# A change to a kernel

A Trainium2 kernel in Tile. Each change is traced through the code before it is run; then its result is given, and at the end why.

## The inputs

From the reference program:

~~~python
D_MODEL = 1024
BATCH = 1
SEQ = 256
DEPTH = 2
GRID_W = 64
CTX_LEN = 256
N_MIXERS = 3
EPS = 1e-6
ROPE_BASE = 10000.0
Q_BLOCK = 128
N_MOD = 6
MLA_HEADS = 8
MLA_NOPE = 128
MLA_ROPE = 64
MLA_V = 128
MLA_Q_RANK = 384
MLA_KV_RANK = 256
HG_HEADS = 8
HG_DK = D_MODEL // HG_HEADS
HG_DV = D_MODEL // HG_HEADS
HG_CHUNK = 64
DF_HEADS = 8
DF_DQK = D_MODEL // (2 * DF_HEADS)
DF_DV = 2 * DF_DQK
D_FF = -(-(8 * D_MODEL) // (3 * 256)) * 256
N_MLA = (DEPTH + N_MIXERS - 1) // N_MIXERS
N_HG = (DEPTH + N_MIXERS - 2) // N_MIXERS
N_DF = DEPTH // N_MIXERS
A_HEADS = 8
A_KV_HEADS = 2
A_GROUP = A_HEADS // A_KV_HEADS
A_HEAD_DIM = 64
A_WIDTH = A_HEADS * A_HEAD_DIM
A_KV_WIDTH = A_KV_HEADS * A_HEAD_DIM
A_SCALE = A_HEAD_DIM ** -0.5
ROPE_THETA = 10000.0
ROPE_FREQS = A_HEAD_DIM // 4
B_GROUPS = 4
B_WIDTH = D_MODEL // 2
B_GROUP_DIM = B_WIDTH // B_GROUPS
POOL_WINDOWS = (2, 4, 8, 16)
EVEN_IN = A_WIDTH + 2 * A_KV_WIDTH + B_WIDTH
EVEN_OUT = A_WIDTH + B_WIDTH
C_HEADS = 16
def setup_inputs(seed=0):
    out = dict(first_inputs(seed))
    for name, value in second_inputs(seed + 1).items():
        if name != "x":
            out[name + "_2"] = value
    return out
def setup_inputs(seed=0):
    import zlib
    import numpy as np
    out = dict(_drawn_inputs(seed))
    spreads = {}
    factors = {'norm1_w': 4.713,
     'norm2_w': 5.658,
     'mla_q_norm_w': 8.0,
     'mla_kv_norm_w': 8.0,
     'mla_qn_w': 8.0,
     'mla_qr_w': 8.0,
     'mla_kn_w': 8.0,
     'mla_kr_w': 8.0,
     'hg_o_norm_w': 25.567,
     'a_q_gain_2': 64.0,
     'a_k_gain_2': 63.711,
     'na_rel_bias_2': 27.593,
     'moe_b_group_2': 64.0,
     'moe_b_expert_2': 58.384,
     'ctx_2': 4.573,
     'c_ctx_2': 5.497,
     'ada_b_2': 8.0,
     'norm_mix_g_2': 6.349,
     'norm_ffn_g_2': 8.0,
     'pool_w_2': 4.028,
     'pool_scale_2': 8.0,
     'odd_w_in_2': 3.927,
     'odd_w_out_2': 3.906,
     'moe_w_group_2': 6.681,
     'moe_w_expert_2': 6.608,
     'moe_w1_2': 6.276,
     'moe_w3_2': 5.834,
     'moe_w2_2': 5.814}
    for name, (base, spread) in spreads.items():
        noise = np.random.default_rng([zlib.crc32(name.encode()), seed]).standard_normal(out[name].shape)
        drawn = base * np.exp(spread * noise) if base else spread * noise
        out[name] = jnp.asarray(drawn.astype(out[name].dtype))
    for name, factor in factors.items():
        out[name] = (out[name] * factor).astype(out[name].dtype)
    return out
~~~

## The kernel

This version passes the check below. Parts that the changes do not touch are left out, as marked.

~~~python
import math
from contextlib import ExitStack, contextmanager
import numpy as np
import concourse.bass as bass
import concourse.tile as tile
from concourse import mybir
F32 = mybir.dt.float32
F32R = mybir.dt.float32r
I32 = mybir.dt.int32
AF = mybir.ActivationFunctionType
ALU = mybir.AluOpType
AX = mybir.AxisListType
PSUM = bass.MemoryType.PSUM
P = 128
D = 1024
NC = 8
T = 512
S = 256
# ... lines 19 to 22 left out
class Columns:
    def __init__(self):
        self.at, self.parts, self.n = {}, [], 0
    def add(self, name, a):
        a = a.reshape(P, -1)
        self.at[name] = (self.n, a.shape[1])
        self.parts.append(a)
        self.n += a.shape[1]
    def joined(self):
        return np.ascontiguousarray(np.concatenate(self.parts, axis=1))
# ... lines 33 to 42 left out
def consts():
# ... lines 44 to 86 left out
    c.add("slot", (np.arange(16)[None] * P + np.arange(P)[:, None]).astype(f))
# ... lines 88 to 117 left out
def smalls(i):
# ... lines 119 to 129 left out
    c.add("kr", two(i["mla_kr_w"][0]))
# ... lines 131 to 138 left out
    c.add("lb", i["hg_lb_logits"].reshape(2, 2, NC, P).transpose(3, 0, 1, 2))
    c.add("cc", np.stack([i["c"][0], i["c_ctx"], i["c_2"][0], i["c_ctx_2"]]).reshape(4, NC, P).transpose(2, 0, 1))
    return c
def feat(x):
    n = x.shape[0]
    return x.T.reshape(NC, P, n).transpose(1, 0, 2)
def layout(i):
# ... lines 146 to 166 left out
    for l in range(2):
        w1 = i["ffn_w1"][l].reshape(NC, P, 22, P)
        w3 = i["ffn_w3"][l].reshape(NC, P, 22, P)
        a[f"ffn13_{l}"] = np.ascontiguousarray(np.stack([w1, w3], 3).transpose(2, 1, 0, 3, 4).reshape(22, P, 2048))
        for g, u in enumerate(pack_ffn2(i["ffn_w2"][l])):
            a[f"ffn2_{l}_{g}"] = u
# ... lines 173 to 195 left out
    a["router"] = np.ascontiguousarray(w.reshape(2, NC, P, 64).transpose(0, 2, 1, 3).reshape(2, P, NC * 64))
    for n in ("w1", "w3"):
        w = i[f"moe_{n}_2"].reshape(2, 32, 2, 4, P, 512).transpose(0, 1, 2, 4, 3, 5)
        a[f"moe_{n}"] = np.ascontiguousarray(w.reshape(2, 32, 2, P, 2048))
# ... lines 200 to 202 left out
class Net:
    def __init__(self, tc, I, out, cat, sat, ctx):
        self.tc, self.nc, self.I, self.out = tc, tc.nc, I, out
# ... lines 206 to 209 left out
        self.ring = pool("ring", 2 * self.RING)
# ... lines 211 to 217 left out
    @contextmanager
    def dense(self, name, ck=45):
        tc = self.tc
        with tc.tile_pool(name=f"ck{name}", bufs=ck) as self.ck:
            with tc.tile_pool(name=f"w{name}", bufs=2) as self.wpool:
                yield
    @contextmanager
    def experts(self, name, ck, ring2):
        tc = self.tc
        with tc.tile_pool(name=f"ck{name}", bufs=ck) as self.ck:
            with tc.tile_pool(name=f"ring{name}", bufs=2 * ring2) as self.ring2:
                with tc.tile_pool(name=f"r{name}", bufs=1) as self.rpool:
                    yield
    def c(self, name):
        g, (o, n) = self.cat[name]
        return self.cst[g][:, o : o + n]
    def s(self, name):
        o, n = self.sat[name]
        return self.sml[:, o : o + n]
    def chunk(self, dt=F32, shape=(P, 512), name="ck"):
        return self.ck.tile(list(shape), dt, tag="ck", name=name)
    def small(self, n=1, name="st"):
        w = 8 if n <= 8 else n
        return self.sm.tile([P, w], F32, tag=f"st{w}", name=name, bufs=16 if w == 8 else 1)[:, :n]
    def row(self):
        return self.cpool.tile([P, 512], F32, tag="rs", name="rs", bufs=2)
    def ps(self, name="ps"):
        return self.psum.tile([P, 512], F32, tag="ps", name=name)
    def raw(self, key, pool=None):
        if key in self.ready:
            return self.ready.pop(key)
        ap = self.I[key[0]][key[1:]] if len(key) > 1 else self.I[key[0]]
        n = ap.shape[-1]
        parts = []
        for i in range(0, n, 1024):
            w = min(n - i, 1024)
            t = (pool or self.ring).tile([P, 1024], F32, tag="raw", name="raw")
            self.nc.sync.dma_start(t[:, :w], ap[..., i : i + w])
            parts.append(t)
        return lambda lo, hi: parts[lo // 1024][:, lo % 1024 : lo % 1024 + hi - lo]
    def fetch(self, keys, pool=None):
        for k in keys:
            self.ready[k] = self.raw(k, pool)
    def split_w(self, key):
        if key in self.cut:
            return self.cut.pop(key)
        n = self.I[key[0]].shape[-1]
        r = self.raw(key)
        eng = self.nc.gpsimd if self.pool_cuts > 0 else self.nc.vector
        self.pool_cuts -= 1
        h = self.wpool.tile([P, 2048], F32R, tag="wh", name="wh")[:, :n]
        l = self.wpool.tile([P, 2048], F32R, tag="wl", name="wl")[:, :n]
        for i in range(0, n, 1024):
            c, rc = slice(i, min(i + 1024, n)), r(i, min(i + 1024, n))
# ... lines 272 to 277 stand in the diff
                if next(self.background[0], self) is self:
                    self.background.pop(0)
    def need(self, key, bank):
        while len(self.mods[key]) <= bank or self.half_done[key]:
            self.tick()
    def later(self, n, fn):
        self.due.append([n, fn])
    def together(self, fns):
        todo = fns[:]
        fns.clear()
        self.later(1, lambda: [f() for f in todo])
    def step(self):
        for d in self.due:
            d[0] -= 1
        for d in [d for d in self.due if d[0] <= 0]:
            self.due.remove(d)
            d[1]()
        if self.side and next(self.side[0], self) is self:
            self.side.pop(0)
    def flush(self):
        while self.due:
            self.due.pop(0)[1]()
    def finish_side(self, ticks=0):
        while self.side:
            if next(self.side[0], self) is self:
                self.side.pop(0)
            self.tick(ticks)
    def pair(self, pool=None):
        if pool:
            t = pool.tile([P, 1024], F32R, tag="raw", name="hl")
            return t[:, :512], t[:, 512:]
        return self.chunk(F32R, name="h"), self.chunk(F32R, name="l")
    def split(self, src, n=512, eng=None, pool=None):
        h, l = self.pair(pool)
        self.nc.scalar.copy(h[:, :n], src)
        (eng or self.nc.vector).tensor_tensor(l[:, :n], src, h[:, :n].bitcast(F32), op=ALU.subtract)
# ... lines 314 to 319 left out
    def linear(self, keys, kc, mc, acts, sl, consume, first=0, then=None):
        n = sl.stop - sl.start
        for u, key in enumerate(keys):
# ... lines 323 to 329 left out
            for m0 in range(0, mc, w):
                pss = [self.ps() for _ in range(w)]
# ... lines 332 to 341 left out
                for _ in range(w):
                    self.step()
                for m in range(m0, m0 + w):
                    consume(first + u * mc + m, pss[m - m0])
# ... lines 346 to 393 left out
    def rsqrt(self, src, ninv, n):
# ... lines 395 to 402 left out
        for _ in range(3):
# ... lines 404 to 419 left out
    def modulated(self, mod, normw, m_shift, m_scale, segs, sl, r=None, pool=None):
        nc = self.nc
        V, ACT, G = nc.vector, nc.scalar, nc.gpsimd
        n = sl.stop - sl.start
        A = self.mod_scale(mod, normw, m_scale)
        if r is None:
            r = self.full_rstd([self.X[:, k, sl] for k in range(NC)], n)
        out, ts = [], {}
        for k in (2, 5, 7):
            t = ts[k] = self.chunk(name="t")
            G.tensor_tensor(t[:, :n], self.X[:, k, sl], r, op=ALU.mult)
        for k in range(NC):
            x = self.X[:, k, sl]
            cols = [(cs, A[:, row * 8 + k : row * 8 + k + 1], self.m(mod, m_shift, row)[:, k : k + 1]) for cs, row in segs]
            if k in ts:
# ... lines 435 to 437 left out
                out.append(self.split(t[:, :n], n, G, pool))
                continue
# ... lines 440 to 463 left out
    def load_consts(self):
        nc, I = self.nc, self.I
# ... lines 466 to 472 left out
        self.X = self.cpool.tile([P, NC, T], F32, name="X")
# ... lines 474 to 479 left out
        self.cs = self.dpool.tile([P, 2, NC, 32], F32, name="cs")
# ... lines 481 to 489 left out
    def ada(self, blk, l, bias, banks=range(3)):
        nc = self.nc
        name = "ada1" if blk == 0 else "ada2"
        for n in banks:
# ... lines 494 to 497 left out
            for k in range(NC):
                r = self.raw((name, l, slice(k * P, (k + 1) * P), slice(n * 2048, (n + 1) * 2048)))
                for j in range(4):
                    nc.tensor.matmul(
# ... lines 502 to 505 left out
                        stop=k == NC - 1,
                    )
                if k < NC - 1:
                    yield
# ... lines 510 to 523 left out
            yield
# ... lines 525 to 528 left out
    def sum_row(self, ps, j, r, sq, start, stop, half=False, n=512):
        w = self.c("halfcol" if half else "onecol")[:, 31 - r : 63 - r]
# ... lines 531 to 573 left out
        held = []
# ... lines 575 to 597 left out
    def mla(self, a, mod, segs, sl):
        nc, I = self.nc, self.I
# ... lines 600 to 602 left out
        def take(k, ps):
# ... lines 604 to 608 left out
            elif k == 2:
# ... lines 610 to 629 left out
        def kr_go():
            scaled(raws[2], self.s("kr"), self.spread(RQ, 1, 0))
            self.rope(raws[2])
            KR.extend(self.split(raws[2][:]))
# ... lines 634 to 649 left out
        def take(k, ps):
# ... lines 651 to 656 left out
            else:
                sums.append(lambda: self.sum_row(s_q2, k - 8, 2, sq, False, True, half=True))
# ... lines 659 to 720 left out
    def token_pieces(self, key, kc, acts, nh, width, out, then=None):
# ... lines 722 to 727 left out
        at = 0
        for t in range(4):
            ts = slice(t * P, (t + 1) * P)
            row = []
            for n in range(nh):
# ... lines 733 to 750 left out
                yield at % per == 0
# ... lines 752 to 757 left out
    def ffn(self, l, a, mod, segs, sl, then):
        nc, I = self.nc, self.I
        n = sl.stop - sl.start
        for g, (h0, nh) in enumerate(HID):
            U, held = [], []
            def take(k, ps):
# ... lines 764 to 766 left out
                p1 = held.pop()
# ... lines 768 to 776 left out
            self.linear(
                [(f"ffn13_{l}", h0 + u) for u in range(nh)], 8, 2, a, asl, take, then=(f"ffn2_{l}_{g}", 0)
            )
            self.linear(
                [(f"ffn2_{l}_{g}", u) for u in range(4)],
# ... lines 782 to 802 left out
    def hg_chain(self, hp, q, fc, kc, fl, kl, V, O, sums, mk, zero):
# ... lines 804 to 820 left out
        qt, kt = q, self.chunk(name="kt")
        nc.vector.tensor_tensor(kt[:], Kf[:], Kb[:], op=ALU.add)
        nc.vector.tensor_tensor(Qf[:], q[:], Tf[:], op=ALU.mult)
        nc.vector.tensor_tensor(Qb[:], q[:], Tb[:], op=ALU.mult)
        yield
        att, far = self.chunk(name="att"), self.chunk(name="far")
        mul = lambda e, o, i: e.tensor_tensor(o, o, i, op=ALU.mult)
        for lev in range(9):
            nqt, nkt = qt, kt
            if lev < 8:
                h = 1 << lev
                blk = lambda t: t[:].rearrange("p (b s h) -> p b s h", s=2, h=h)
                nqt, nkt = self.chunk(name="qt"), self.chunk(name="kt")
# ... lines 834 to 850 left out
            for k in range(2):
                for t in range(2):
                    s_ = 1 - t if lev == 8 else t
                    nc.tensor.matmul(
                        ps[:, (2 * k + t) * P : (2 * k + t + 1) * P],
                        kt[:, k * S + s_ * P : k * S + (s_ + 1) * P],
# ... lines 857 to 862 left out
            elif lev < 8:
# ... lines 864 to 870 left out
            qt, kt = nqt, nkt
# ... lines 872 to 880 left out
            elif lev == 1:
# ... lines 882 to 894 left out
            yield
# ... lines 896 to 909 left out
        yield
# ... lines 911 to 914 left out
    def hgrn_(self, a, mod, hpool):
        nc, I = self.nc, self.I
# ... lines 917 to 922 left out
        O, G = [], []
        sums = self.psum.tile([P, 512], F32, tag="ps", name="osum")
        for hp in range(4):
# ... lines 926 to 928 left out
            fc, kc, fl, kl = ([self.chunk(name=nm) for _ in range(2)] for nm in ("fc", "kc", "fl", "kl"))
# ... lines 930 to 934 left out
            def take_z(d):
                def take(k, ps):
# ... lines 937 to 939 left out
                    ft, kt = self.chunk(name="f"), self.chunk(name="k")
                    nc.scalar.activation(ft[:], ps[:], AF.Sigmoid)
                    nc.scalar.activation(kt[:], ps[:], AF.Sigmoid, scale=-1.0)
                    nc.vector.tensor_scalar(fl[d][:, ks], ft[:, S:], o_, l_, op0=ALU.mult, op1=ALU.add)
                    nc.vector.tensor_scalar(kl[d][:, ks], kt[:, S:], o_, None, op0=ALU.mult)
                    nc.vector.tensor_scalar(fc[d][:, ks], ft[:, :S], o_, l_, op0=ALU.mult, op1=ALU.add)
                    nc.vector.tensor_scalar(kc[d][:, ks], kt[:, :S], o_, None, op0=ALU.mult)
# ... lines 947 to 952 left out
            G.append(g)
# ... lines 954 to 959 left out
        for hp in range(4):
            rb = self.spread(R, hp, 0)
            ot = O[hp]
            nc.vector.scalar_tensor_tensor(ot[:], ot[:], self.s("on"), rb[:], op0=ALU.mult, op1=ALU.mult)
            nc.gpsimd.tensor_tensor(ot[:], ot[:], G[hp][:], op=ALU.mult)
# ... lines 965 to 978 left out
    def even(self, a, mod, segs, sl, start):
        nc, I = self.nc, self.I
        cnt = [self.chunk(name="cnt") for _ in range(2)]
# ... lines 982 to 985 left out
        def take(k, ps):
# ... lines 987 to 1004 left out
            if k == 4:
                sq = self.square(ps[:])
                K.append(t)
                def norm():
                    self.sum_row(sums, 0, 0, sq, True, True, half=True)
# ... lines 1010 to 1016 left out
            elif k == 5:
                def turn():
                    tp = self.ps("vt")
                    for c in range(4):
                        nc.tensor.transpose(tp[:, c * P : (c + 1) * P], t[:, c * P : (c + 1) * P], self.c("ident"))
                    v = self.chunk(name="ev")
                    nc.scalar.copy(v[:], tp[:])
                    V.append(v)
                self.later(1, turn)
# ... lines 1026 to 1060 left out
        self.linear([("ev_in", u) for u in (3, 4)], 8, 2, a, sl, take, first=6, then=("ev_in", 2))
        self.linear([("ev_in", 2)], 8, 2, a, sl, take, first=4, then=("ev_in", 0))
        self.linear([("ev_in", u) for u in (0, 1)], 8, 2, a, sl, take)
        while first := [d for d in self.due if d[1].__name__ == "go"]:
            self.due.remove(first[0])
            first[0][1]()
# ... lines 1067 to 1108 left out
    def odd(self, a, mod, early, start):
        nc, I = self.nc, self.I
# ... lines 1111 to 1120 left out
        V = [[] for _ in range(4)]
        vkeys = [("od_in", 8 + u) for u in range(4)]
        V[0] = self.token_major(vkeys[0], 8, a, 1, 256)
        def values():
            for u in range(1, 4):
                yield from self.token_pieces(vkeys[u], 8, a, 1, 256, V[u], vkeys[u + 1] if u < 3 else None)
# ... lines 1127 to 1138 left out
                    hs = slice(64 * hh, 64 * hh + 64)
                    def scores(c=c, qc=qc, hh=hh, hs=hs):
                        if qc == 0:
                            bias(c + 1, hh)
                        ps = self.ps("sc")
                        q = self.X[hs, c, qc * P : (qc + 1) * P]
                        nc.tensor.matmul(ps[:], q, K[c][hs, :], start=True, stop=True)
                        nc.vector.tensor_tensor(
                            ps[:, S:T], ps[:, S:T], cur[c, hh][:, qc * S : (qc + 1) * S], op=ALU.add
                        )
                        return ps
                    def apply(pt, c=c, qc=qc, hh=hh, hs=hs):
                        if qc == 0 and hh == 0:
                            cur["o"] = self.ps("o")
                        o = cur["o"]
                        v0 = (c % 2) * P + 64 * hh
                        for kc in range(4):
                            nc.tensor.matmul(
                                o[hs, qc * P : (qc + 1) * P],
                                V[c // 2][kc][0][:, v0 : v0 + 64],
                                pt[:, kc * P : (kc + 1) * P],
                                start=kc == 0,
                                stop=kc == 3,
                            )
                        if qc == 1 and hh == 1:
                            A.append(self.split(o[:, :S], S))
                    units.append((scores, T, 1.0, apply))
        self.attend(units)
        self.finish_side()
        self.fetch(early[:-1], self.early)
        segs = [(slice(0, S), 0)]
        key = early[-1]
        cols = self.X[:, :, 0:S]
        nc.sync.dma_start(cols, I[key[0]][key[1:]].rearrange("p (a b) -> p a b", a=NC))
        self.ready[key] = lambda lo, hi: cols[:, lo // S : hi // S, :]
# ... lines 1174 to 1184 stand in the diff
        TC = n // P
        G = 2 if n == T else 4
        cap = P // G
        NG = 32 // G
        order = self.expert_keys(l, G)
        whole = n < T
        hh, hl = [None] * (2 * TC), [None] * (2 * TC)
        hot_ins = []
        A, y, L = entry.A, entry.y, entry.L
        V, ACT = nc.vector, nc.scalar
        row_of = [row for t in range(TC) for cs, row in segs if cs.start <= t * P < cs.stop]
        ident = self.c("ident")
        dg, sb = {}, {}
        for half in range(2):
            for _, row in segs:
                d = dg[row, half] = self.chunk(name="dg")
                nc.gpsimd.tensor_tensor(
                    d[:].rearrange("p (k e) -> p k e", k=4),
                    ident.unsqueeze(1).broadcast_to([P, 4, P]),
                    A[:, row * 8 + half * 4 : row * 8 + half * 4 + 4].unsqueeze(2).broadcast_to([P, 4, P]),
                    op=ALU.mult,
                )
        def turn(half):
            for _, row in segs:
                ps = self.ps("sb")
                shift = self.m(mod, 3, row)
                for c in range(4):
                    k = half * 4 + c
                    nc.tensor.matmul(
                        ps[:, c * P : (c + 1) * P], shift[:, k : k + 1].broadcast_to([P, P]), ident, start=True, stop=True
                    )
                sb[row] = self.chunk(name="sb")
                ACT.copy(sb[row][:], ps[:])
            for t in range(TC):
                tp = self.ps("htp")
                row = row_of[t]
                for c in range(4):
                    x = self.X[:, half * 4 + c, sl.start + t * P : sl.start + (t + 1) * P]
                    nc.tensor.matmul(
                        tp[:, c * P : (c + 1) * P], x, dg[row, half][:, c * P : (c + 1) * P], start=True, stop=True
                    )
                x = self.chunk(name="tx")
                if half == 0 and t < 3:
                    ACT.activation(x[:], tp[:], AF.Copy, scale=y[:, t : t + 1])
                    nc.gpsimd.tensor_tensor(x[:], x[:], sb[row][:], op=ALU.add)
                else:
                    with tc.issue_after(hot_ins[-1] if half else both_ins[-1]):
                        V.scalar_tensor_tensor(x[:], tp[:], y[:, t : t + 1], sb[row][:], op0=ALU.mult, op1=ALU.add)
                if whole:
                    hh[2 * t + half] = x
                    continue
                h = self.chunk(F32R, name="th")
                lo = self.chunk(F32R, name="tl")
                ACT.copy(h[:], x[:])
                nc.gpsimd.tensor_tensor(lo[:], x[:], h[:].bitcast(F32), op=ALU.subtract)
                hh[2 * t + half], hl[2 * t + half] = h, lo
# ... lines 1241 to 1243 left out
        def R(*shape):
            cnt[0] += 1
            return rp.tile([P, *shape], F32, name=f"r{l}_{cnt[0]}")
# ... lines 1247 to 1273 left out
        both_ins.append(V.tensor_tensor(both[:, :TC], oh1[:], oh2[:], op=ALU.add).ins)
        turn(0)
# ... lines 1276 to 1310 left out
        def keys(lo):
            out = []
            for i in range(2):
# ... lines 1314 to 1316 left out
                V.tensor_scalar(b_[:], k[:], float(cap), None, op0=ALU.is_lt)
                V.tensor_tensor(a_[:], a_[:], b_[:], op=ALU.mult)
                V.scalar_tensor_tensor(k[:], ek[i][:], float(cap), k[:], op0=ALU.mult, op1=ALU.add)
# ... lines 1320 to 1323 left out
        def key_rows(kt, tile):
            kr = []
            for i in range(2):
                ps = rows(kt[i][:])
                t = tile()
                nc.scalar.copy(t[:, :n], ps[:, :n])
                kr.append(t)
            return kr
        def gather(kt, base, width):
            ks = []
            for i in range(2):
                k = self.sm.tile([P, 8], F32, tag="ks", name="ks", bufs=4)
                V.tensor_scalar(k[:, :TC], kt[i][:], base, None, op0=ALU.subtract)
                ks.append(k)
            iota = self.c("iota")[:, :width]
            hot = []
            for t in range(TC):
                if t % 2 == 0:
                    hot.append(self.chunk(F32 if whole else F32R, name="hot"))
                d = hot[-1][:, (t % 2) * 256 : (t % 2) * 256 + width]
                e = self.chunk(name="hot1")
                V.tensor_scalar(e[:, :width], iota, ks[0][:, t : t + 1], None, op0=ALU.is_equal)
                last = V.scalar_tensor_tensor(d, iota, ks[1][:, t : t + 1], e[:, :width], op0=ALU.is_equal, op1=ALU.add)
                hot_ins.append(last.ins)
            xe = []
            per = 512 // width
            def get(i):
                while len(xe) <= i:
                    ps = self.ps("ga")
                    for j in range(per):
                        k = len(xe) + j
                        o = ps[:, j * width : (j + 1) * width]
                        fs = slice((k % 4) * P, (k % 4 + 1) * P)
                        for t in range(TC):
                            d = hot[t // 2][:, (t % 2) * 256 : (t % 2) * 256 + width]
                            parts = [x[2 * t + k // 4] for x in ((hh,) if whole else (hh, hl))]
                            for part in parts:
                                begin, end = t == 0 and part is parts[0], t == TC - 1 and part is parts[-1]
                                nc.tensor.matmul(o, part[:, fs], d, start=begin, stop=end)
                    x = self.chunk(name="xe")
                    nc.scalar.copy(x[:], ps[:])
                    for j in range(per):
# ... lines 1366 to 1372 stand in the diff
                for half in range(2):
                    ws = [weights(name, x, half) for x in range(G)]
                    for c in range(4):
                        k = half * 4 + c
# ... lines 1377 to 1383 stand in the diff
                                start=k == 0,
                                stop=k == NC - 1,
                            )
                hid.append(ps)
# ... lines 1388 to 1393 stand in the diff
            ut = self.chunk(name="ut")
            ACT.copy(ut[:], tp[:])
            if not wr:
                kr += key_rows(kt, row_tile)
                weight_rows()
            hot = self.chunk(F32R, name="chot")
            e = self.chunk(name="c1")
            V.tensor_scalar(e[:, :n], kr[0][:, :n], slot, None, op0=ALU.is_equal)
            V.scalar_tensor_tensor(hot[:, :n], kr[1][:, :n], slot, e[:, :n], op0=ALU.is_equal, op1=ALU.add)
            ww = []
            for i in range(2):
                s_ = self.small(1)
                V.scalar_tensor_tensor(
                    e[:, :n], kr[i][:, :n], slot, wr[i][:], op0=ALU.is_equal, op1=ALU.mult, accum_out=s_
                )
                ww.append(s_)
            sw = self.small(1)
            V.tensor_tensor(sw, ww[0], ww[1], op=ALU.add)
            ys = [self.ps("y") for _ in range(2)]
            for half in range(2):
                ws = [weights("w2", x, half) for x in range(G)]
                for c in range(2):
                    hc = half * 2 + c
                    for nh in range(2):
                        wc = [w(2 * c + nh) for w in ws]
                        for x in range(G):
                            nc.tensor.matmul(
                                ys[nh][x * cap : (x + 1) * cap, :],
                                ut[:, hc * P + x * cap : hc * P + (x + 1) * cap],
                                wc[x],
                                start=hc == 0,
                                stop=hc == 3,
                            )
            yo = []
            for nh in range(2):
                yh, yl = self.chunk(F32R, name="yh"), self.chunk(F32R, name="yl")
# ... lines 1430 to 1433 left out
        def combine(parts, spread=()):
            for k in range(NC):
                ps = self.ps("comb")
                fs = slice((k % 4) * P, (k % 4 + 1) * P)
                for i, (yo, hot) in enumerate(parts):
                    nc.tensor.matmul(ps[:, :n], yo[k // 4][0][:, fs], hot[:, :n], start=i == 0, stop=False)
                    nc.tensor.matmul(ps[:, :n], yo[k // 4][1][:, fs], hot[:, :n], start=False, stop=i == len(parts) - 1)
                self.gated_add(k, ps, mod, 5, segs, sl, k in spread)
        kt, kr = keys(0.0), []
        nxt = [0]
        rings = [self.ring] * self.RING + [self.ring2] * (self.ring2.bufs // 2)
        extra = int(self.early is not None)
        if self.early:
            rings = [self.early] * (self.early.bufs // 2) + rings
        def static(g):
            def get(nm, x, half):
                i = nxt[0]
                key = (f"moe_{nm}", l, g * G + x, half)
                assert order[i] == key
                nxt[0] += 1
                t = self.raw(key, rings[(i - extra) % len(rings)])
                return lambda c: t(c * 512, (c + 1) * 512)
            return get
        wa, wb = R(TC), R(TC)
        def choice_weights():
            V.tensor_reduce(most[:], pp[:, TC * 32 : (TC + 1) * 32], axis=AX.X, op=ALU.max)
            ge, gw = R(TC, 4), R(TC)
            V.tensor_tensor(ge[:], gl, bc(gm[:], 4), op=ALU.subtract)
            ACT.activation(ge[:], ge[:], AF.Exp)
            V.tensor_reduce(gw[:], ge[:], axis=AX.X, op=ALU.add)
            V.reciprocal(gw[:], gw[:])
            V.tensor_tensor(wb[:], m2[:], m1[:], op=ALU.subtract)
            ACT.activation(wb[:], wb[:], AF.Exp)
            V.tensor_scalar(wa[:], wb[:], 1.0, None, op0=ALU.add)
            V.reciprocal(wa[:], wa[:])
            V.tensor_tensor(wa[:], wa[:], gw[:], op=ALU.mult)
            V.tensor_tensor(wb[:], wb[:], wa[:], op=ALU.mult)
        wr = []
        free = [r[:, i : i + n] for r in (self.row(), self.row()) for i in range(0, T, n)]
        def row_tile():
            return free.pop(0) if free else rp.tile([P, n], F32, name="row", bufs=2)
        def weight_rows():
            for w in (wa, wb):
                ps = rows(w[:])
                t = row_tile()
                nc.scalar.copy(t[:], ps[:, :n])
                wr.append(t)
        def overflow():
            mc_, rn = most, self.sm.tile([P, 1], I32, tag="rn", name="rn", bufs=1)
            rounds = R(n // cap if n // cap > 1 else 1)
            nr = n // cap - 1
            edges = self.c("iota")[:, 0:nr]
            V.tensor_scalar(rounds[:, 0:nr], edges, float(cap), float(cap), op0=ALU.mult, op1=ALU.add)
            V.tensor_scalar(rounds[:, 0:nr], rounds[:, 0:nr], mc_[:], None, op0=ALU.is_lt)
            V.tensor_reduce(mc_[:], rounds[:, 0:nr], axis=AX.X, op=ALU.add)
            V.tensor_copy(rn[:], mc_[:])
            r = nc.values_load(
                rn[0:1, 0:1], min_val=0, max_val=nr, skip_runtime_bounds_check_because="a count of nr comparisons"
            )
            lo_t = self.small(1, name="lo")
            sl_t = self.small(1, name="sl")
            b_t = self.small(1, name="b")
            V.memset(lo_t[:], float(cap))
            views = {nm: I[f"moe_{nm}"][l].rearrange("(g x) h p f -> g x h p f", x=G) for nm in ("w1", "w3", "w2")}
            with tc.For_i(0, r, 1):
                kt = keys(lo_t[:])
                kr = key_rows(kt, lambda: free.pop(0) if free else self.chunk(name="kr"))
                V.tensor_copy(sl_t[:], self.c("slot")[:, 0:1])
                V.memset(b_t[:], 0.0)
                with tc.For_i(0, NG, 1) as gi:
                    def dyn(nm, x, half):
                        def quarter(c):
                            t = self.chunk(name="ov")
                            src = views[nm][bass.ds(gi, 1), x, half, :, c * 512 : (c + 1) * 512]
                            nc.sync.dma_start(t[:], src.rearrange("a p f -> (a p) f"))
# ... lines 1509 to 1537 stand in the diff
        whole = [(slice(0, S), 1), (slice(S, T), 0)]
        latent = [(slice(0, S), 0)]
        al, lat = slice(0, T), slice(S, T)
        m0, m1, n0, n1 = (self.mods[k] for k in ((0, 0), (0, 1), (1, 0), (1, 1)))
        with self.dense("a"):
            r = self.full_rstd([self.X[:, k, :] for k in range(NC)], T)
            for _ in self.ada(0, 0, "ab1_0", (0,)):
                pass
            a = self.modulated(m0, "norm1_0", 0, 1, whole, al, r=r)
            self.background += [
                self.ada(0, 0, "ab1_0", (1, 2)),
                self.ada(0, 1, "ab1_1"),
            ]
            self.mla(a, m0, whole, al)
            self.fill = 5
            a = self.modulated(m0, "norm2_0", 3, 4, whole, al)
            self.ffn(0, a, m0, whole, al, ("hg_in", 1))
            self.pace = 0
            self.need((0, 1), 2)
            self.background += [self.ada(1, 0, "ab2_0"), self.ada(1, 1, "ab2_1")]
            self.fill = 3
            a = self.modulated(m1, "norm1_1", 0, 1, whole, al)
            nc.gpsimd.dma_start(self.X[:, :, 0:S], I["ctx2"])
            self.hgrn(a, m1)
            a = self.modulated(m1, "norm2_1", 3, 4, latent, lat)
            self.ffn(1, a, m1, latent, lat, ("ev_in", 3))
            a = self.modulated(n0, "nmix_0", 0, 1, whole, al)
            self.need((1, 0), 0)
            self.pace = 1
            entry = self.even(a, n0, whole, al, lambda: Entry(self, 0, n0, "nffn_0", whole, al))
            self.pace = 0
            self.need((1, 1), 2)
            self.fill = 0
# ... lines 1571 to 1577 stand in the diff
            with self.dense("b", 28):
                self.pool_cuts = 2
                a = self.modulated(n1, "nmix_1", 0, 1, whole, al, r, self.early)
                entry = self.odd(
                    a, n1, self.expert_keys(1, 4)[: self.EARLY + 1], lambda: Entry(self, 1, n1, "nffn_1", latent, lat)
                )
                self.fetch(self.expert_keys(1, 4)[self.EARLY + 1 : self.EARLY + 1 + self.RING])
                entry.finish()
            with self.experts("1", 12, 7):
                self.moe(1, entry, n1, latent, lat, [])
                r = self.full_rstd([self.X[:, k, lat] for k in range(NC)], S, (1, 3, 5, 7))
                ts = [self.chunk(name="fin") for k in range(NC // 2)]
                out = [ts[k // 2][:, (k % 2) * S : (k % 2 + 1) * S] for k in range(NC)]
                for k in range(NC):
                    nc.scalar.mul(out[k], self.X[:, k, lat], self.s("fin")[:, k : k + 1])
                for j in range(NC // 2):
                    for k in (2 * j, 2 * j + 1):
                        eng = nc.gpsimd if k in (3, 5, 7) else nc.vector
                        eng.tensor_tensor(out[k], out[k], r, op=ALU.mult)
                    nc.sync.dma_start(self.out[:, 2 * j : 2 * j + 2, :], ts[j][:].rearrange("p (a b) -> p a b", a=2))
class Entry:
    def __init__(self, net, l, mod, normw, segs, sl):
        self.net, self.segs, self.sl = net, segs, sl
        nc = net.nc
        self.n = sl.stop - sl.start
        self.A = A = net.mod_scale(mod, normw, 4)
        rw = net.chunk(name="rw")
        nc.sync.dma_start(rw[:], net.I["router"][l])
        self.rw = {}
        self.cb = net.sm.tile([P, 2, 36], F32, tag="cb", name="cb", bufs=1)
        rv = rw[:].rearrange("p (k e) -> p k e", k=NC)
        for _, row in segs:
            col = lambda t: t.unsqueeze(2).broadcast_to([P, NC, 64])
            w = self.rw[row] = net.chunk(name="rws")
            nc.vector.tensor_tensor(w[:].rearrange("p (k e) -> p k e", k=NC), rv, col(A[:, row * 8 : row * 8 + 8]), op=ALU.mult)
            w = net.chunk(name="rwb")
            nc.gpsimd.tensor_tensor(w[:].rearrange("p (k e) -> p k e", k=NC), rv, col(net.m(mod, 3, row)), op=ALU.mult)
            nc.vector.tensor_reduce(
                self.cb[:, row], w[:].rearrange("p (k e) -> p e k", k=NC)[:, 0:36], axis=AX.X, op=ALU.add
            )
        def add_up():
            ps = net.ps("cb")
            for _, row in segs:
# ... lines 1621 to 1625 left out
    def chunks(self, ks):
        net, nc, n = self.net, self.net.nc, self.n
        if self.s1 is None:
            self.s1, self.lg = net.ps("s1"), {row: net.ps("lg") for _, row in self.segs}
# ... lines 1630 to 1632 left out
        for i in range(0, len(ks), 2):
            for cs, row in self.segs:
                for k in ks[i : i + 2]:
                    j = 64 * (k % 2)
                    nc.tensor.matmul(
# ... lines 1638 to 1641 left out
                        stop=k >= NC - 2,
                    )
        for k, sq in zip(ks, sqs):
            j = 32 * (k % 4)
            nc.tensor.matmul(
                self.s1[j : j + 32, :n], net.c("ones")[:, :32], sq[:, :n], start=k < 4, stop=k >= 4
            )
    def finish(self):
        net, nc, n = self.net, self.net.nc, self.n
        TC = n // P
        e, lg = net.row(), net.row()
        nc.scalar.copy(e[:, :n], self.s1[:, :n])
        for cs, row in self.segs:
            nc.vector.tensor_copy(lg[:, cs], self.lg[row][:, cs])
        s2 = net.ps("s2")
        for t in range(TC):
            nc.tensor.matmul(
                s2[:, t : t + 1], e[:, t * P : (t + 1) * P], net.c("ones4")[:, 0:1], start=True, stop=True
            )
        tp = net.ps("lgt")
        for t in range(TC):
            nc.tensor.matmul(
                tp[:, t * 36 : (t + 1) * 36], lg[:, t * P : (t + 1) * P], net.c("fold"), start=True, stop=True
            )
        self.y = net.rsqrt(s2[:, :TC], 1.0 / D, TC)
        self.L = net.sm.tile([P, 4, 36], F32, tag="L", name="L", bufs=1)[:, :TC]
        for t in range(TC):
            row = next(row for cs, row in self.segs if cs.start <= t * P < cs.stop)
            nc.vector.scalar_tensor_tensor(
                self.L[:, t],
                tp[:, t * 36 : (t + 1) * 36],
                self.y[:, t : t + 1],
                self.cb[:, row],
                op0=ALU.mult,
                op1=ALU.add,
            )
def kernel(**inputs):
# ... lines 1679 to 1685 stand in the diff
    }
    out = nc.dram_tensor("out_0_dram", (P, NC, S), F32, kind="ExternalOutput").ap()
    with tile.TileContext(nc) as tc, ExitStack() as ctx:
        Net(tc, I, out, cat, sat, ctx).run()
    r = run_bass_kernel_spmd(nc, [{f"in_{k}_dram": v for k, v in arrays.items()}], core_ids=[0])
    o = r.results[0]["out_0_dram"]
    return np.ascontiguousarray(o.transpose(1, 0, 2).reshape(D, S).T)[None]
~~~

## The check

Each version is built for the chip and then run in the instruction-level simulator with its race detector on. The run must end, and the outputs must be finite and agree with the reference within bounds. A version can fail by a data race, a semaphore race, a deadlock, NaN or inf, wrong values, a read of memory that it has not written, or a refusal by the build. The simulator fills memory that was never written with NaN and refuses most reads of bytes that still belong to an earlier tile. Tile gives a tile its slot at its first write; tiles of one tag take their slots in the order in which the code first writes them, while other ready work may be reordered; a deadlock over slots is found when the kernel is built. The race detector takes semaphore waits and drains, with what follows from them, as order. Queue order serves between TensorE's matmuls and transposes, except in the row-tile case below; on another engine it does not order a compute instruction's write after an earlier compute instruction's read, whatever the distance. It also counts as data races, when nothing orders them, two engines on one PSUM bank and 32-partition quadrant, reads included; two matmuls from different row tiles of one tiling mode into one bank and quadrant; and two Pool instructions in which different Q7 cores both read or both write the same 16 partitions, the cores being counted from each operand's start partition. A wait on an engine's compute instruction covers its earlier compute instructions. Most reads of SBUF or PSUM bytes last written under another tensor's name are refused, padding included.

## Change 1, to the kernel above

~~~diff
--- before.py
+++ after.py
@@ -272,6 +272,14 @@
             self.nc.scalar.copy(h[:, c], rc)
             eng.tensor_tensor(l[:, c], rc, h[:, c].bitcast(F32), op=ALU.subtract)
         return h, l
+    @contextmanager
+    def behind(self, ins):
+        bb = self.nc.cur_bb
+        if not any(i is ins for i in bb.bb.instructions):
+            yield
+            return
+        with self.tc.issue_after(ins):
+            yield
     def tick(self, n=1):
         for _ in range(n):
             if self.background:
@@ -1174,11 +1182,19 @@
         return self.last(start(), "od_out", A, slice(0, S), mod, segs, lat)
     def expert_keys(self, l, G):
         out = []
-        for g in range(32 // G):
-            for name in ("w1", "w3", "w2"):
+        def add(g, names):
+            for name in names:
                 for half in range(2):
-                    out += [(f"moe_{name}", l, g * G + x, half) for x in range(G)]
+                    out.extend((f"moe_{name}", l, g * G + x, half) for x in range(G))
+        n, lag = 32 // G, self.lag(G)
+        for g in range(n + lag):
+            if g < n:
+                add(g, ("w1", "w3"))
+            if g >= lag:
+                add(g - lag, ("w2",))
         return out
+    def lag(self, G):
+        return 1 if G == 2 else 0
     def moe(self, l, entry, mod, segs, sl, after):
         nc, I, tc = self.nc, self.I, self.tc
         n = sl.stop - sl.start
@@ -1366,7 +1382,7 @@
                         xe.append(x[:, j * width : (j + 1) * width])
                 return xe[i]
             return get
-        def group(xe, off, weights, slot, kr):
+        def first(xe, off, weights):
             hid = []
             for name in ("w1", "w3"):
                 ps = self.ps(name)
@@ -1377,7 +1393,7 @@
                         wc = [w(c) for w in ws]
                         xk = xe(k)
                         for x in range(G):
-                            nc.tensor.matmul(
+                            end = nc.tensor.matmul(
                                 ps[x * cap : (x + 1) * cap, :],
                                 xk[:, off + x * cap : off + (x + 1) * cap],
                                 wc[x],
@@ -1388,6 +1404,8 @@
             u = self.chunk(name="u")
             ACT.activation(u[:], hid[0][:], AF.Silu)
             V.tensor_tensor(u[:], u[:], hid[1][:], op=ALU.mult)
+            return u, end.ins
+        def second(u, weights, slot, kr):
             tp = self.ps("utp")
             for c in range(4):
                 nc.tensor.transpose(tp[:, c * P : (c + 1) * P], u[:, c * P : (c + 1) * P], self.c("ident"))
@@ -1509,29 +1527,54 @@
                             return t[:]
                         return quarter
                     xe = gather(kt, b_t[:], P)
-                    combine([group(xe, 0, dyn, sl_t[:], kr)])
+                    u, _ = first(xe, 0, dyn)
+                    combine([second(u, dyn, sl_t[:], kr)])
                     V.tensor_scalar(sl_t[:], sl_t[:], float(P), None, op0=ALU.add)
                     V.tensor_scalar(b_t[:], b_t[:], float(P), None, op0=ALU.add)
                 V.tensor_scalar(lo_t[:], lo_t[:], float(cap), None, op0=ALU.add)
-        for gp in range(NG // 2):
+        lag = self.lag(G)
+        hidden, parts, xe = {}, {}, None
+        def ends(g):
+            u = hidden.pop(g)
+            parts[g] = second(u, static(g), self.c("slot")[:, g : g + 1], kr)
+        def joins(gp):
+            combine([parts.pop(2 * gp), parts.pop(2 * gp + 1)], (1, 3, 5) if not after and gp == NG // 2 - 1 else ())
+        for g in range(NG):
+            gp, j = divmod(g, 2)
             apart = whole and gp == 0
-            if not apart:
+            if apart:
+                xe = gather(kt, float(j * P), P)
+            elif g == 0 or (j == 0 and not lag):
                 xe = gather(kt, float(gp * 256), 256)
-            if gp:
+                if g:
+                    xe(NC - 1)
+            if g == 0:
+                turn(1)
+                with tc.issue_after(hot_ins[-1]):
+                    choice_weights()
+            hidden[g], end = first(xe, 0 if apart else j * P, static(g))
+            if not lag:
+                ends(g)
+                if j:
+                    joins(gp)
+                    if gp == 3:
+                        overflow()
+                continue
+            if j and g + 1 < NG:
+                xe = gather(kt, float((gp + 1) * 256), 256)
+            if j and gp:
+                with self.behind(end):
+                    joins(gp - 1)
+                if gp == 1:
+                    overflow()
+            if g:
+                with self.behind(end):
+                    ends(g - 1)
+            if j and g + 1 < NG:
                 xe(NC - 1)
-            parts = []
-            for j in range(2):
-                g = gp * 2 + j
-                if apart:
-                    xe = gather(kt, float(j * P), P)
-                if g == 0:
-                    turn(1)
-                    with tc.issue_after(hot_ins[-1]):
-                        choice_weights()
-                parts.append(group(xe, 0 if apart else j * P, static(g), self.c("slot")[:, g : g + 1], kr))
-            combine(parts, (1, 3, 5) if not after and gp == NG // 2 - 1 else ())
-            if gp == (3 if whole else 0):
-                overflow()
+        if lag:
+            ends(NG - 1)
+            joins(NG // 2 - 1)
         self.fetch(after)
     def run(self):
         nc, tc, I = self.nc, self.tc, self.I
@@ -1571,7 +1614,7 @@
             self.fetch(self.expert_keys(0, 2)[: self.RING])
             entry.finish()
         self.begin.close()
-        with self.experts("0", 28, 8):
+        with self.experts("0", 39, 7):
             self.moe(0, entry, n0, whole, al, [("od_in", 4 + u) for u in range(4)] + [("od_in", u) for u in range(2)])
             r = self.full_rstd([self.X[:, k, al] for k in range(NC)], T)
         with self.tc.tile_pool(name="early", bufs=2 * self.EARLY) as self.early:
@@ -1679,7 +1722,7 @@
     import concourse.bacc as bacc
     from concourse.bass_utils import run_bass_kernel_spmd
     arrays, cat, sat = layout(inputs)
-    nc = bacc.Bacc("TRN2", target_bir_lowering=False, num_devices=1)
+    nc = bacc.Bacc("TRN2", target_bir_lowering=False, num_devices=1, dynamic_dma_scratch_size=2048)
     I = {
         k: nc.dram_tensor(f"in_{k}_dram", v.shape, mybir.dt.from_np(v.dtype), kind="ExternalInput").ap()
         for k, v in arrays.items()
~~~

### Trace

1. The hunks in order.
- `behind`: new helper that wraps `tc.issue_after(ins)` only when `ins` lies in the current block.
- `expert_keys`, `lag`: for G=2 the "w2" keys of group g follow the "w1"/"w3" keys of group g+1; touches tag "raw" in `ring` and `ring2`.
- `group` is split into `first` (PSUM "w1", "w3", chunk `u`, returns `end.ins`) and `second` (utp, ut, ys, yh/yl, chot).
- Overflow body calls `first` then `second`.
- Main loop rewritten per group; `overflow()` moves from gp 0 to gp 1 for layer 0.
- `experts("0", 39, 7)`: `ck` 28 to 39 slots, `ring2` 16 to 14 slots.
- `dynamic_dma_scratch_size=2048`.

2. Key order against `assert order[i] == key`. Layer 0: n=512, G=2, cap=64, NG=16, lag=1, `whole` false. The list is g0 w1,w3; g1 w1,w3; g0 w2; g2 w1,w3; g1 w2; ...; g15 w1,w3; g14 w2; g15 w2. The loop calls `first(0)`, `first(1)`, `ends(0)`, `first(2)`, `ends(1)`, ..., `first(15)`, `ends(14)`, then `ends(NG - 1)`. Inside each, half runs outside x, as in `add`. The two sequences match. Layer 1: n=256, G=4, NG=8, lag=0, so the list is the old one.

3. Layer 1 path. g=0 and g=1: `apart`, gather of width 128 each, offset 0. g=2,4,6: `j == 0 and not lag`, gather then `xe(NC - 1)`. `joins(gp)` follows each odd g, and overflow comes at gp 3, after the last join. This repeats the old sequence call for call.

4. Indices in the lagged path. At g=1: `first` uses the gp0 `xe` at offset 128, then `gather(kt, 256.0, 256)` rebinds `xe`, `ends(0)`, `xe(7)`. At g=2: offset 0 into the gp1 gather, `ends(1)`. At g=3: `first`, gather for gp2, `joins(0)` pops parts 0 and 1 (made at g=1, g=2), overflow, `ends(2)`. At g=15: no gather, `joins(6)` pops 12 and 13, `ends(14)`; the tail runs `ends(15)`, `joins(7)`. Every part is joined once, with slot column g. All eight `xe` entries of a pair are produced before `xe` is rebound, since `first` calls `xe(k)` up to k=7.

5. Who writes `kr` and `wr` before use? `ends(0)` at g=1 runs `if not wr: kr += key_rows(...)`, after `choice_weights()` at g=0 wrote `wa`, `wb`, `most`. `free` holds two rows for n=512; both go to `kr`, so the overflow takes `self.chunk(name="kr")`. `most` is written at g=0 and read at g=3. The overflow's `kt` and `kr` are local names. Whether `keys` draws fresh tiles is in lines left out.

6. Can `behind(end)` close a cycle? It adds an edge from `end` to later TensorE instructions in `joins(gp - 1)` and `ends(g - 1)`. `end` is the last w3 matmul of group g. It depends on `xe`, the w1/w3 ring tiles and a PSUM slot, all written earlier in code order than the block. The ring tiles wait on readers of earlier keys: w3(g) sits before w2(g-1) in both list and code, so it never waits on a w2(g-1) reader. At g=3, `ends(2)` comes after the `For_i`; if the current block no longer holds `end`, `if not any(...)` yields without an edge. Whether `nc.cur_bb.bb.instructions` exists under that name is not printed.

7. Live `ck` slots outside the loop, 39 available. `hh`/`hl`: 2*TC = 8 each, 16 permanent. `part` = yh, yl for two nh plus chot = 5. At g=0 `turn(1)` holds dg 2, sb 2, hot 2, tx 1 on top of at most 16. At g=3 before `joins(0)`: 16 + u2, u3 (2) + parts 0,1 (10) + hot (2) + hot1 (1) + old xe (4, last read by `first(3)`) = 35. At g=2 `ends(1)`: 16 + xe 4 + u 2 + part0 5 + ut, chot, c1, four y = 7, total 34. At odd g, `xe(NC - 1)`: 16 + u 1 + part 5 + hot 2 + xe 4 = 28. All fit 39.

8. Live slots across the overflow loop at g=3. Carried: 16 + u2 + u3 + two `hot` tiles not yet read = 20, leaving 19. Body: kr 2, hot 2, hot1 1, xe with width 128 gives per=4, so 2, ov 2 at a time, u, ut, chot, c1, four y. The peak in `second` is kr 2 + ut 1 + ov 2 + chot 1 + c1 1 + y 4 = 11, plus whatever `keys` draws. The old version carried 16 of 28 and left 12 for this same body, so the room grows from 12 to 19.

9. The carried `hot` tiles are written before the loop and read by `xe(NC - 1)` after it; `u2` likewise by `ends(2)`. Each is held under its own name until its last reader, so the loop's chunks cannot take those slots. The closure `get` binds its own `hot` and `xe` lists.

10. PSUM across the loop: `joins(0)` drains each "comb" through `gated_add`; w1/w3 of g=3 are read by the Silu and multiply inside `first`. No `ps` tile is carried. In code order `ends(g - 1)` opens utp and two ys after the last readers of hid. Matmul shapes and engines in `first` and `second` are the old ones.

11. Ring slots. `rings` has RING + 7 entries; each key of 2048 columns takes 2 slots; `ring2` has 14 slots for 7 keys. `first` holds G=2 keys per half at a time, and each key is consumed in the order of its load. Key i takes its slots in the pool of key i - len(rings), long consumed in code order. The prefetch `expert_keys(0, 2)[: self.RING]` uses the new list and index i below RING maps to `self.ring`. Only prefetch depth shrinks.

12. SBUF growth. `ck`: +11 x 2048 = +22528 B per partition. `ring2`: -2 x 4096 = -8192 B. Net +14336 B. The Trainium skill's page "SBUF — State Buffer" gives a 16 KiB descriptor scratch; at 2048 B it frees 16384 - 2048 = 14336 B, exactly the growth. The margin in this phase is therefore the old one. RING and the other pools are left out, so the total cannot be formed.

13. The smaller scratch. The same page says this carveout is the ring for GpSimd-issued DMA descriptors. The printed GpSimd DMA is `nc.gpsimd.dma_start(self.X[:, :, 0:S], I["ctx2"])`: 128 x 8 runs of 1024 B, so 1024 write descriptors over 16 engines, 64 each, 64 x 16 B = 1024 B plus one completion entry. "Debugging Trainium Hangs" warns that too many descriptors for the carveout hang. With 16 partitions per direction at 2048 B, 32 KiB stand against about 16.3 KiB needed, which fits. The builder's own capacity rule is not printed, and the Trainium skill does not say.

14. Weighing. Key order, indices, slot counts and space all close on printed lines. The riskiest new access is the read of the `hot` tiles and `u2` after the overflow loop; it is closed by `xe(NC - 1)` and `ends(g - 1)` being their recorded readers, with 19 free slots for the body, and by the `if not any(...)` test in `behind`. Remaining possibilities, none shown by the code: a build refusal over the 2048 B scratch or `cur_bb`, then a slot deadlock from reordering. The forecast is a pass.

Verdict before the run: it passes the check (chance of passing: 72 in 100).

### Result

The version deadlocked.

~~~text
DeadlockException: Deadlock detected!
Tile kr_13189 (needed by I-13152, BassTileLoopBlock from kernel.py::1516) is waiting for a slot of tag 'ck' of pool 'ck0' (bufs=39); only 20 of that tag's slots are held (by hot_13065, hot_13072, th_12320, th_12332, th_12344, th_12355, th_12445, th_12456, th_12467, th_12478, tl_12321, tl_12333, tl_12345, tl_12356, tl_12446, tl_12457, tl_12468, tl_12479, u_12930, u_13058), but this control-flow block can't start until as many are free as its body uses.
Tile raw_13746 (needed by I-13747, InstDMACopy from kernel.py::255) is waiting for a slot of tag 'raw' (without tag= or offset=, a tile's tag is its name) of pool 'ring' (bufs=12); all of that tag's slots are held by raw_13538, raw_13540, raw_13542, raw_13544, raw_13554, raw_13556, raw_13558, raw_13560, raw_13655, raw_13657, raw_13742, raw_13744.
Tile raw_13799 (needed by I-13800, InstDMACopy from kernel.py::255) is waiting for a slot of tag 'raw' (without tag= or offset=, a tile's tag is its name) of pool 'ring0' (bufs=14); all of that tag's slots are held by raw_13659, raw_13661, raw_13671, raw_13673, raw_13675, raw_13677, raw_13688, raw_13690, raw_13692, raw_13694, raw_13704, raw_13706, raw_13708, raw_13710.
If the tiles on a line above must be live at the same time, raise bufs= for their tag or give some of them another tag.
  line 1731, in kernel: with tile.TileContext(nc) as tc, ExitStack() as ctx:
~~~

## Trying a fix

The first line names `kr_13189`, a chunk of the overflow body. The loop block cannot start: of 39 'ck' slots, 20 are held, by 8 `th`, 8 `tl`, `u_12930`, `u_13058`, `hot_13065` and `hot_13072`. The last four are u2, u3 and the next pair's gather tiles. Their readers, `ends` and `xe(NC - 1)`, need chunks first written after the loop, so they cannot go ahead of it. The body likely was sized to the 23 slots beside the `th` and `tl` tiles it reads, while 19 are free. The lagged `if gp == 1: overflow()` set this off; the two 'raw' lines follow from it. This repair starts the loop with no foreign chunk carried across. With the lag kept, that holds only after `joins(NG // 2 - 1)`.

~~~diff
--- before.py
+++ after.py
@@ -1566,6 +1566,4 @@
                 with self.behind(end):
                     joins(gp - 1)
-                if gp == 1:
-                    overflow()
             if g:
                 with self.behind(end):
@@ -1576,4 +1574,5 @@
             ends(NG - 1)
             joins(NG // 2 - 1)
+            overflow()
         self.fetch(after)
     def run(self):
~~~

After the last join, every `u`, `hot`, `xe` and part has had its readers, so only the 16 `th` and `tl` chunks stay live and 23 slots are free. `most`, `wa`, `wb` and the rows are kept in other pools, and `free` is still empty. Key order is untouched. The static groups' highest count stays near 35 of 39. The risks left are the scratch of 2048 bytes, the space total and an ordering fault that the deadlock hid. Chance of passing: 77 in 100.

The patched version passed the check.

The run confirms that layer 0 builds and agrees with the call after the last join; it was not run on a chip, and the count of 23 was not tested alone. The patch cures the fault for the check and gives up the overflow between groups. "need chunks first written after the loop" is false: the first such readers are TensorE instructions that write the PSUM tiles `utp` and `ga`, while chunks come later. "that holds only after `joins(NG // 2 - 1)`" is too strong as well: the message also allows another tag for the carried tiles, which would let the call stay between groups. That was not tried.

## Why change 1 failed

The deciding rule comes from the message: as it puts it, this control-flow block can't start until as many slots of the tag are free as its body uses. That need is not printed and is no fixed peak: it exceeded 19 here, yet the old kernel passed with 12 free. There `overflow()` followed `combine`, when every chunk still live was one that the body's own `gather` reads.

On a chip. The build stops while the instructions are being ordered, so no program exists and nothing reaches a chip.

The trace in hindsight. Step 8 counted the carried tiles exactly, then closed on "The old version carried 16 of 28 and left 12 for this same body, so the room grows from 12 to 19." It assumed that a loop needs only its peak of live tiles (11) and that this need stays fixed when `bufs` changes. Neither was checked.

The printed code shows this difference between the two cases, besides `bufs`; that it kept the loop from starting is inferred. The old 16 are all read inside the body by `gather` (`hh`, `hl`). The four new ones are never touched there, and the body draws at least 66 chunks (48 of them `ov`), more than the pool has slots. The old pass therefore covered no such case.

Step 9's "the loop's chunks cannot take those slots" is true, but it describes the blockage rather than a safeguard, so step 14 was wrong to close on it. The other risks in step 14, the 2048 B scratch and `cur_bb`, are still in the patched version, and the check accepted both.

To carry over. When a change reorders code around a `tc.For_i`, list the tiles of each tag the body allocates from that are written before the loop, used again after it, and untouched inside it. Where the body draws more tiles than the tag has slots, do not clear such tiles by a peak-liveness count or by the free slots of an earlier version.
